# A change to a kernel

A Trainium2 kernel in raw Bass. Each change is traced through the code before it is run; then its result is given, and at the end why.

## The inputs

From the reference program:

~~~python
D_MODEL = 1024
BATCH = 1
SEQ = 128
DEPTH = 2
DEC_BATCH = 1
DEC_SEQ = 512
PAST_LEN = 128
GRID_W = 64
POS_BASE = 10000.0
N_EVEN = (DEPTH + 1) // 2
N_ODD = DEPTH // 2
N_DIR = 2
A_HEADS = 12
A_HEAD_DIM = 64
D_A = A_HEADS * A_HEAD_DIM
DECAY_LORA = 64
AAA_LORA = 64
GATE_LORA = 128
B_GROUPS = 4
B_GROUP_DIM = 64
D_B = B_GROUPS * B_GROUP_DIM
D_C = 512
CONV_WIDTH = 31
D_HEADS = 4
D_HEAD_DIM = 128
D_D = D_HEADS * D_HEAD_DIM
CHUNK = 128
N_EXPERTS = 16
D_EXPERT = 1024
EC_FACTOR = 2
RMS_EPS = 1e-6
LN_EPS = 1e-5
GN_EPS = 64e-5
kernel_name = 'hybrid_rwkv7_fnet_conformer_gmlp_ec_moe_diffusion_step'
~~~

The reference program's inputs, by name, type and shape:

~~~text
x_prompt: float32 [1, 128, 1024]
x_sample: float32 [1, 512, 1024]
state_wkv: float32 [1, 1, 2, 12, 64, 64]
c: float32 [1, 1024]
c_ctx: float32 [1024]
mod_w: float32 [2, 1024, 6144]
mod_b: float32 [2, 6144]
norm_mix: float32 [2, 1024]
norm_ffn: float32 [2, 1024]
final_norm: float32 [1024]
ev_w_in: float32 [1, 1024, 2560]
ev_w_out: float32 [1, 1024, 1024]
ev_mu_rkv: float32 [1, 3, 768]
ev_mu_wag: float32 [1, 3, 1024]
ev_w0: float32 [1, 2, 768]
ev_w1: float32 [1, 2, 1024, 64]
ev_w2: float32 [1, 2, 64, 768]
ev_a0: float32 [1, 2, 768]
ev_a1: float32 [1, 2, 1024, 64]
ev_a2: float32 [1, 2, 64, 768]
ev_g1: float32 [1, 1024, 128]
ev_g2: float32 [1, 128, 768]
ev_k_k: float32 [1, 768]
ev_k_a: float32 [1, 768]
ev_r_k: float32 [1, 12, 64]
ev_gn_w: float32 [1, 768]
ev_gn_b: float32 [1, 768]
od_w_in: float32 [1, 1024, 2048]
od_w_out: float32 [1, 1024, 1024]
od_conv_w: float32 [1, 31, 512]
od_conv_b: float32 [1, 512]
od_cln_g: float32 [1, 512]
od_cln_b: float32 [1, 512]
od_vln_g: float32 [1, 512]
od_vln_b: float32 [1, 512]
od_w_s: float32 [1, 4, 128, 128]
od_b_s: float32 [1, 4, 128]
moe_router: float32 [2, 1024, 16]
moe_router_b: float32 [2, 16]
moe_w_gate: float32 [2, 16, 1024, 1024]
moe_w_up: float32 [2, 16, 1024, 1024]
moe_w_down: float32 [2, 16, 1024, 1024]
~~~

## The kernel

This version passes the check below. Parts that the changes do not touch are left out, as marked.

~~~python
from contextlib import ExitStack, contextmanager
import numpy as np
import concourse.bass as bass
from concourse import mybir
ALU = mybir.AluOpType
ACT = mybir.ActivationFunctionType
AX = mybir.AxisListType
F32 = mybir.dt.float32
F32R = mybir.dt.float32r
U8 = mybir.dt.uint8
U32 = mybir.dt.uint32
P = 128
D = 1024
KC = D // P
NS, NP = 512, 128
T = NS + NP
NT = T // P
ST = NS // P
SEGS = ((0, 0, NS), (1, NS, T))
HP = 6
HD = 64
# ... lines 22 to 28 left out
VEC = {}
# ... lines 30 to 35 left out
CST = {}
# ... lines 37 to 49 left out
def build(nc, t):
    ctx = ExitStack()
    with ctx:
# ... lines 53 to 56 left out
        def sem(name):
            if name.startswith(("slab", "act_done", "dve_done", "pool_done", "sp_done", "pe_done", "swdma")):
                if name not in lasting:
                    lasting[name] = ctx.enter_context(nc.semaphore(name))
                return lasting[name]
            if name not in passing:
                passing[name] = scope[-1].enter_context(nc.semaphore(name))
            return passing[name]
# ... lines 65 to 132 left out
        def keep_route_bias(dve):
# ... lines 134 to 136 left out
            dve.tensor_tensor(route_bias[:, 0:ST], bcast(got[:, 0], 1, ST), bcast(br, 1, ST), ALU.add).then_inc(dve_done, 1)
            dve.tensor_tensor(route_bias[:, ST], got[:, 1], br, ALU.add).then_inc(dve_done, 1)
# ... lines 139 to 141 left out
        def make_diag(pool, l):
            pool.wait_ge(sem("router_read"), 1).then_inc(sem("router_read"), -1)
            for r in range(2):
                pool.tensor_tensor(diag[:, r], bcast(ident, 1, KC), bcast(gain[:, 2 * l + 1, :, r], 2, P), ALU.mult).then_inc(pool_done, 1)
            pool.wait_ge(pool_done, 2).then_inc(pool_done, -2)
# ... lines 147 to 194 left out
        def V(name, a=0, b=None):
            lo, hi = VEC[name]
            return vec[:, lo + a:(lo + b) if b is not None else hi]
        def C(name):
            lo, hi = CST[name]
            return cst[:, lo:hi] if hi <= NKEEP else work["tables"][:, lo - NKEEP:hi - NKEEP]
# ... lines 201 to 215 left out
        for name in [f"slab{n}" for n in range(8)] + ["slab_free"] + ["act_done", "dve_done", "pool_done", "sp_done", "pe_done"]:
            sem(name)
        act_done, dve_done, pool_done, sp_done = (sem(e + "_done") for e in ("act", "dve", "pool", "sp"))
        @contextmanager
        def mixer_memory(layer):
            with ExitStack() as mem:
# ... lines 222 to 224 left out
                m8 = mem.enter_context(nc.sbuf_tensor(f"m8_{layer}", [P, LEVELS, 2, 2 * HD], U8))
# ... lines 226 to 313 left out
        PAIR0 = (NT * 2 * 2 * 4 * P + NT * 2 * 2 * 2 * HD + NT * 2 * 2 * HD, NT * 2 * 2 * 4 * P + NT * 2 * 2 * 2 * HD + NT * 2 * 2 * HD + KC * 3 * P + 2 * P)
# ... lines 315 to 372 left out
        def opening():
# ... lines 374 to 388 left out
            m32 = spare[:, D + 2 * T:D + 2 * T + LEVELS * 4 * HD]
# ... lines 390 to 392 left out
            with stage() as block:
# ... lines 394 to 419 left out
                def _(pool):
                    pool.memset(mean1024[:, :], 1.0 / D).then_inc(pool_done, 1)
                    pool.memset(mean512[:, :], 1.0 / 512).then_inc(pool_done, 1)
                    pool.memset(ones[:, :], 1.0).then_inc(pool_done, 1)
                    for n, v in enumerate((RMS_EPS, LN_EPS, GN_EPS)):
                        pool.memset(eps[:, n:n + 1], v).then_inc(pool_done, 1)
                    pool.wait_ge(pool_done, 6).then_inc(pool_done, -6)
# ... lines 427 to 431 left out
                    for c in range(KC):
                        g = x[:, c, 0:NS].rearrange("p (r w) -> p r w", w=64)
                        pos = bcast(row[:, c], 2, 64) if c < 4 else bcast(col[:, c - 4], 1, 8)
                        pool.tensor_tensor(g, g, pos, ALU.add).then_inc(pool_done, 1)
                        pool.wait_ge(pool_done, 1).then_inc(pool_done, -1)
# ... lines 437 to 439 left out
                    pool.tensor_copy(work["m8"][:, :, :, :].rearrange("p l z n -> p (l z n)"), m32).then_inc(pool_done, 1)
                    pool.wait_ge(pool_done, 1).then_inc(pool_done, -1)
                @block.tensor
                def _(pe):
# ... lines 444 to 457 left out
                    def along_tokens(m):
                        for tt in range(ST):
                            for k in range(2):
                                pe.matmul(pair(1 + m)[:, 0:NS], utok[:, tt, m, k], dfs[:, tt, k], start=tt + k == 0, stop=(tt, k) == (ST - 1, 1))
                        for k in range(2):
                            last = pe.matmul(pair(1 + m)[:, NS:T], utok[:, ST, m, k], dfp[:, k], start=k == 0, stop=k == 1)
# ... lines 464 to 508 left out
                    def done(*names):
                        act.wait_ge(act_done, 1).then_inc(act_done, -1)
                        for name in names:
                            act.sem_inc(sem(name), 1)
# ... lines 513 to 542 left out
                    def done(n=1):
                        dve.wait_ge(dve_done, n).then_inc(dve_done, -n)
# ... lines 545 to 600 left out
        def even_heads():
# ... lines 602 to 604 left out
            xx = ca(NT, 2, 2, 2, HD)
            yw = ca(NT, 2, 2, HD)
            us = Carve(ca.at - NT * 4 * HD)(2, NT, P)
# ... lines 608 to 619 left out
            s0 = ca(2, NT, P)
# ... lines 621 to 626 left out
            ec = ca(2, NT)
            ctr = ca(NT)
            stin = ca(2, HD)
            sout = ca(2, HD)
            stmp = ca(2, P)
            ecc = ca(2, NT)
# ... lines 633 to 641 left out
            invT = lambda g, z, hh, lo, hi: xx[lo:hi, g, z, 0, hh]
            inv = lambda g, z, hh, lo, hi: xx[lo:hi, g, 1 - z, 1, hh]
            slotT = lambda z, hh: z * 2 * HD + hh * HD
            slotN = lambda z, hh: (1 - z) * 2 * HD + hh * HD
# ... lines 646 to 648 left out
            s0f = s0.rearrange("p z t n -> p (z t) n")
# ... lines 650 to 653 left out
            def cells_of(ap, j):
                return ap[:, j:NT + ST - j:NT + ST - 1 - 2 * j]
            steps = [[(0, j), (1, ST - 1 - j)] + ([(0, ST), (1, ST)] if j == 0 else []) for j in range(ST)]
            with stage() as block:
                @block.sync
                def _(sp):
                    wv, w2v = wqkv, wlow
                    stv = t["state"].rearrange("z q p v -> q p z v")
# ... lines 662 to 670 left out
                    def load_state(i):
                        sp.dma_start(stin, stv[bass.ds(i, 1)].rearrange("a p z v -> p (a z) v")).then_inc(sem("state_in"), 16)
# ... lines 673 to 680 left out
                    with sp.Fori(0, HP - 1) as i:
# ... lines 682 to 685 left out
                        sp.wait_ge(sem("state_free"), 1).then_inc(sem("state_free"), -1)
# ... lines 687 to 696 left out
                    sp.wait_ge(sem("state_free"), 1).then_inc(sem("state_free"), -1)
# ... lines 698 to 705 left out
                def _(pe):
                    HALF = ((0, HD), (HD, P))
# ... lines 708 to 712 left out
                                last = pe.matmul(pair(q)[:, a:b], win[:, c, s], h[:, c, a:b], start=c == 0, stop=c == KC - 1)
                        if chunks[-1] == KC - 1:
                            last.then_inc(sem("e_ready"), 1)
                    def low_ranks(s, places):
                        for a, b in halves:
                            for z, q in enumerate(places):
                                last = pe.matmul(pair(q)[:, a:b], w2[z * HD:z * HD + HD, s], lora[z * HD:z * HD + HD, s, a:b], start=True, stop=True)
                                if b == T:
                                    last.then_inc(sem("e_ready"), 1)
                    def knorm(q):
                        pe.wait_ge(sem("sq_ready"), 1).then_inc(sem("sq_ready"), -1)
                        for a, b in halves:
                            last = pe.matmul(pair(q)[:, a:b], headones, kk[:, a:b], start=True, stop=True)
                        last.then_inc(sem("e_ready"), 1)
                    def bonus():
                        pe.wait_ge(sem("bonus_in"), 1).then_inc(sem("bonus_in"), -1)
                        for a, b in halves:
                            last = pe.matmul(pair(1)[:, a:b], headones, shf[:, 0, a:b], start=True, stop=True)
                        last.then_inc(sem("bonus_sum"), 1)
                    def take_weights():
                        pe.wait_ge(sem("win_in"), 64).then_inc(sem("win_in"), -64)
                    FILL = {
                        1: (lambda: slot_read(),),
                        2: (lambda: slot_read(), lambda: low_ranks(1, (0, 1))),
                        3: (lambda: slot_read(), lambda: project(Q, 0, (0, 1, 2))),
                        4: (lambda: project(Q, 0, (3, 4, 5)),),
                        5: (lambda: slot_read(), lambda: knorm(1), lambda: project(Q, 0, (6, 7))),
                        6: (lambda: slot_read(2), lambda: project(VV, 0, (0, 1))),
                        7: (lambda: project(VV, 0, (2, 3)),),
                        8: (lambda: project(VV, 0, (4, 5)),),
                        9: (lambda: project(VV, 0, (6,)),),
                        10: (lambda: project(VV, 0, (7,)),),
                    }
                    def ahead(n):
                        for piece in FILL.get(n, ()):
                            piece()
                    def y_variance():
                        pe.wait_ge(sem("ysq_ready"), 1).then_inc(sem("ysq_ready"), -1)
                        for a, b in halves:
# ... lines 752 to 758 stand in the diff
                                lo, hi = hh * HD, hh * HD + HD
                                last = pe.matmul(ps[:, bank, q * P + lo:q * P + hi], mat[:, tt, z, hh, 2], vtok[:, tt, lo:hi], start=False, stop=hh == 1)
                        last.then_inc(sem("r_ready"), 1)
                    def heads(following):
                        n = 0
                        for tt in range(NT):
                            if tt in QUERY_ENDS[:-1]:
                                pe.wait_ge(sem("feat_ready"), 1).then_inc(sem("feat_ready"), -1)
                            for z in range(2):
                                if n == 2:
                                    pe.wait_ge(sem("ymean_read"), 1).then_inc(sem("ymean_read"), -1)
                                if n >= 4:
                                    pe.wait_ge(sem("mat_read"), 2).then_inc(sem("mat_read"), -2)
                                for k, src in enumerate((nb, kp)):
                                    for hh in range(2):
                                        lo, hi = hh * HD, hh * HD + HD
                                        last = pe.matmul(ps[:, 4 + (n + 2 + hh) % 4, k * 256:(k + 1) * 256], src[lo:hi, z, tt], ar[lo:hi, z, tt], start=True, stop=True)
                                last.then_inc(sem("mat_ready"), 2)
                                n += 2
                            if tt == 0:
                                pe.wait_ge(sem("gate_read"), 1).then_inc(sem("gate_read"), -1)
                            if tt >= 2:
                                pe.wait_ge(sem("tok_copied"), 1).then_inc(sem("tok_copied"), -1)
                            for z in range(2):
                                pe.transpose(ps[:, tt % 2, z * P:(z + 1) * P], nb[:, z, tt], ident)
                                last = pe.transpose(ps[:, tt % 2, (2 + z) * P:(3 + z) * P], kp[:, z, tt], ident)
                            last.then_inc(sem("tok_ready"), 1)
                            if tt == 0:
                                bonus()
                            if tt == 3:
                                pe.wait_ge(sem("bonus_read"), 1).then_inc(sem("bonus_read"), -1)
                                for k in range(NT):
                                    last = pe.transpose(pair(1)[:, k * P:(k + 1) * P], rkv[:, VV, k * P:(k + 1) * P], ident)
                                last.then_inc(sem("vtok_ready"), 1)
                        pe.wait_ge(sem("vtok_copied"), 1).then_inc(sem("vtok_copied"), -1)
                        y_variance()
                        pe.wait_ge(sem("mat_read"), 4).then_inc(sem("mat_read"), -4)
                        pe.sem_inc(sem("mat_masked"), 1)
                        pe.wait_ge(sem("tok_copied"), 2).then_inc(sem("tok_copied"), -2)
# ... lines 798 to 803 left out
                        def correct(q):
# ... lines 805 to 808 left out
                            if q < NT:
                                for k, (lo, hi) in enumerate(HALF):
                                    to, te = HALF[1 - k]
                                    pe.matmul(ps[to:te, zb, 0:4 * HD].rearrange("p (u n) -> p u n", u=4), eye64[lo:hi],
                                              mat[lo:hi, g, :, :, 0, lo:hi].rearrange("p z h n -> p (z h) n"), start=True, stop=True)
                            for z in range(2):
                                for hh in range(2):
                                    if q >= NT:
                                        for lo, hi in HALF:
                                            pe.matmul(ps[lo:hi, zb, slotT(z, hh):slotT(z, hh) + HD], yw[lo:hi, g, z, hh], invT(g, z, hh, lo, hi), start=True, stop=True)
                                    for k, (lo, hi) in enumerate(HALF):
                                        if q >= NZ - NT and k == z:
                                            continue
                                        to, te = HALF[1 - k] if q >= NT else (lo, hi)
                                        lhs, rhs = (invT(g, z, hh, lo, hi), yw[lo:hi, g, z, hh]) if q >= NT else (mat[lo:hi, g, z, hh, 0, lo:hi], eye64[lo:hi])
                                        last = pe.matmul(ps[to:te, zb + 1, slotN(z, hh):slotN(z, hh) + HD], lhs, rhs, start=True, stop=True)
                            last.then_inc(sem("z_ready"), 1)
                        def middle(u):
# ... lines 827 to 829 left out
                            for z in range(2):
                                for hh in range(2):
                                    for k, (lo, hi) in enumerate(HALF):
                                        to, te = HALF[1 - k]
                                        at = (z * 2 + hh) * HD
                                        last = pe.matmul(ps[to:te, 2 + u % 2, at:at + HD], mat[lo:hi, g, z, hh, 0, lo:hi], inv(g, z, hh, lo, hi), start=True, stop=True)
                            last.then_inc(sem("yw_ready"), 1)
                        def corner_middle(u):
# ... lines 838 to 840 left out
                            for hh in range(2):
                                for z, (lo, hi) in enumerate(HALF):
                                    to, te = HALF[1 - z]
                                    last = pe.matmul(ps[lo:hi, 2 + u % 2, hh * HD:(hh + 1) * HD], mat[lo:hi, g, z, hh, 0, to:te], inv(g, z, hh, lo, hi), start=True, stop=True)
                            last.then_inc(sem("yw_ready"), 1)
                        def corner(g):
                            upto("yw_copied", NZ - NT + g + 1)
                            first, end, bank = CORNERS[g >= CORNERS[1][0]]
                            for hh in range(2):
                                for z, (lo, hi) in enumerate(HALF):
                                    at = (g - first) * P + hh * HD
                                    last = pe.matmul(ps[lo:hi, bank, at:at + HD], yw[lo:hi, g, 0, hh], invT(g, z, hh, lo, hi), start=True, stop=True)
                            if g == end - 1:
                                last.then_inc(sem("corner_ready"), 1)
                        for q in range(NZ + 2):
# ... lines 856 to 861 left out
                            if q == NZ:
                                if following:
# ... lines 864 to 870 left out
                            if following and q == 2:
                                take_weights()
                            if following and q % 3 == 2 and q < 3 * KC:
# ... lines 874 to 877 left out
                        if following:
# ... lines 879 to 883 left out
                        for j, cells in enumerate(steps):
                            if j:
                                old_state(j, 6)
                                if following:
                                    ahead(3 * j)
                                pe.wait_ge(sem("r_copied"), 1).then_inc(sem("r_copied"), -1)
                            for q, (z, tt) in enumerate(cells):
                                for hh in range(2):
                                    lo, hi = hh * HD, hh * HD + HD
                                    last = pe.matmul(ps[:, 7, q * P + lo:q * P + hi], mat[:, tt, z, hh, 0], rs[:, q, lo:hi], start=True, stop=True)
                            last.then_inc(sem("u_ready"), 1)
                            if following:
                                ahead(3 * j + 1)
                            if not following:
                                keep_busy(pe, 5, 3)
                            pe.wait_ge(sem("u_copied"), 1).then_inc(sem("u_copied"), -1)
                            if j == ST - 1:
                                break
                            if j == 1:
                                pe.wait_ge(sem("s_read"), 1).then_inc(sem("s_read"), -1)
                            for q, (z, tt) in enumerate(cells):
                                pe.matmul(ps[:, 4, q * P:(q + 1) * P], tokm[:, tt, 2 + z], vtok[:, tt], start=True, stop=False)
                                last = pe.matmul(ps[:, 4, q * P:(q + 1) * P], tokm[:, tt, z], us[:, z, tt], start=False, stop=True)
                            last.then_inc(sem("s_ready"), 1)
                            if not following:
                                keep_busy(pe, 5, 5)
                            if following:
                                ahead(3 * j + 2)
                        for tt in range(NT):
                            for z in range(2):
                                last = pe.matmul(pair(3)[:, tt * P:(tt + 1) * P], s0[:, z, tt], ar[:, z, tt, 1], start=z == 0, stop=False)
                            if following and tt + 1 in QUERY_ENDS[1:]:
                                last.then_inc(sem("ar_read"), 1)
                            for z in range(2):
                                for hh, (lo, hi) in enumerate(HALF):
                                    pe.matmul(pair(3)[lo:hi, tt * P:(tt + 1) * P], us[:, z, tt, lo:hi], mat[:, tt, z, hh, 1], start=False, stop=False)
                            if tt == 0:
                                pe.wait_ge(sem("mat_joined"), 1).then_inc(sem("mat_joined"), -1)
                            for hh, (lo, hi) in enumerate(HALF):
                                last = pe.matmul(pair(3)[lo:hi, tt * P:(tt + 1) * P], vtok[:, tt, lo:hi], mat[:, tt, 0, hh, 3], start=False, stop=True)
                        last.then_inc(sem("y_ready"), 1)
                        if following:
                            slot_read()
                        pe.wait_ge(sem("wg_in"), 16).then_inc(sem("wg_in"), -16)
                        for a, b in halves:
                            last = pe.matmul(pair(0)[:, a:b], wg, lora[:, 2, a:b], start=True, stop=True)
                        last.then_inc(sem("gate_ready"), 1)
                        pe.wait_ge(sem("y_sbuf"), 1).then_inc(sem("y_sbuf"), -1)
                        for a, b in halves:
# ... lines 933 to 941 stand in the diff
                                out_chunk(pe, 1, c, c == 0, False)
                    def slabs(a, b):
                        for n in range(a, b):
                            mod_slab(pe, n)
                    pe.wait_ge(sem("slab4"), 64).then_inc(sem("slab4"), -64)
                    project(K, 0, range(KC))
                    low_ranks(0, (1, 2))
                    slabs(18, 19)
                    slot_read(2)
                    low_ranks(1, (0, 1))
                    slabs(19, 20)
                    slot_read()
                    knorm(2)
                    slot_read()
                    project(Q, 0, range(KC))
                    slabs(20, 21)
                    slot_read()
                    project(VV, 1, range(KC))
                    slabs(21, 2 * PARTS)
                    slot_read(3)
                    mod_turn(pe, PARTS - EARLY, 5)
                    for i in range(HP - 1):
                        heads(True)
                    heads(False)
                @block.scalar
                def _(act):
                    def done(*names):
                        act.wait_ge(act_done, 1).then_inc(act_done, -1)
                        for name in names:
                            act.sem_inc(sem(name), 1)
                    def copy_raw(s, q, *names):
                        act.wait_ge(sem("e_ready"), 1).then_inc(sem("e_ready"), -1)
                        if s == VV:
                            act.wait_ge(sem("r_shifted"), 1).then_inc(sem("r_shifted"), -1)
                        act.activation(proj[:, place[s]], pair(q), ACT.Copy).then_inc(act_done, 1)
                        done("raw_ready", "e_read", *names)
                    def decay_tanh(z, lw=lw, q=None):
                        if z == 0:
                            act.wait_ge(sem("hv_act"), 1).then_inc(sem("hv_act"), -1)
                        act.wait_ge(sem("e_ready"), 1).then_inc(sem("e_ready"), -1)
# ... lines 982 to 1017 left out
                    def y_root():
                        act.wait_ge(sem("yvar_ready"), 1).then_inc(sem("yvar_ready"), -1)
                        act.activation(root, pair(1), ACT.Sqrt, scale=1.0 / HD, bias=eps[:, 2:3]).then_inc(act_done, 1)
                        done("yroot_ready")
                    def heads(following):
# ... lines 1023 to 1033 left out
                        for u in range(NZ):
                            g, w = u % NT, 4 * HD if u < NZ - NT else 2 * HD
                            act.wait_ge(sem("yw_ready"), 1).then_inc(sem("yw_ready"), -1)
                            act.activation(yw[:, g].rearrange("p z h n -> p (z h n)")[:, 0:w], ps[:, 2 + u % 2, 0:w], ACT.Copy).then_inc(sem("yw_copied"), 1)
                            if u == 3 * KC:
                                act.wait_ge(sem("tail_done"), 1).then_inc(sem("tail_done"), -1)
                                if following:
                                    copy_raw(K, 0)
                        for first, end, bank in CORNERS:
                            n = end - first
                            act.wait_ge(sem("corner_ready"), 1).then_inc(sem("corner_ready"), -1)
                            act.activation(mat[0:HD, first:end, 0, :, 0, HD:P], ps[0:HD, bank, 0:n * P].rearrange("p (t h n) -> p t h n", t=n, h=2), ACT.Copy).then_inc(act_done, 1)
                            act.activation(mat[HD:P, first:end, 1, :, 0, 0:HD], ps[HD:P, bank, 0:n * P].rearrange("p (t h n) -> p t h n", t=n, h=2), ACT.Copy).then_inc(act_done, 1)
                            act.wait_ge(act_done, 1).then_inc(act_done, -1)
                            done("corner_copied")
                        if following:
                            decay_tanh(0, q=2)
                        for j, cells in enumerate(steps):
                            if j:
                                copy_r(j, 6)
                            if following and j == ST - 1:
                                act.sem_inc(sem("states_read"), 1)
                            if following and j == 1:
# ... lines 1057 to 1062 left out
                            if j == 0:
                                act.activation(us[:, :, ST], ps[:, 7, 2 * P:4 * P].rearrange("p (u n) -> p u n", u=2), ACT.Copy).then_inc(act_done, 1)
                                act.wait_ge(act_done, 1).then_inc(act_done, -1)
                            done("u_copied")
                            if following:
# ... lines 1068 to 1075 left out
                                if j == ST - 1:
                                    copy_raw(VV, 0, "win_free")
                        if following:
# ... lines 1079 to 1081 left out
                        done("y_sbuf", *(() if following else ("mat_free",)))
                        if following:
# ... lines 1084 to 1090 left out
                        if not following:
                            y_root()
                    copy_raw(K, 0)
                    decay_tanh(0, q=1)
                    decay_tanh(1, (lw0, bon), 2)
                    icl_tanh(0, 0)
                    icl_tanh(1, 1)
                    k_squares()
                    rel_done()
                    exps(0)
                    k_root(2)
                    rel_done()
                    exps(1)
                    copy_raw(Q, 0)
                    copy_raw(VV, 1, "win_free")
                    copy_rows(act)
                    act.wait_ge(sem("ahead_done"), 1).then_inc(sem("ahead_done"), -1)
                    act.sem_inc(sem("gate_read"), 1)
                    act.sem_inc(sem("gate_copied"), 1)
                    copy_bonus()
                    act.activation(ysq, rkv[:, VV], ACT.Square).then_inc(act_done, 1)
                    done("ysq_ready")
                    for i in range(HP - 1):
                        heads(True)
                    heads(False)
                @block.gpsimd
                def _(pool):
                    pool.memset(s0, 0.0).then_inc(pool_done, 1)
                    pool.memset(gnv, 0.0).then_inc(pool_done, 1)
                    pool.wait_ge(pool_done, 2).then_inc(pool_done, -2)
                    pool.sem_inc(sem("s0_zero"), 1)
                    with pool.Fori(0, HP) as i:
                        for s in (K, Q, VV):
                            src, out = proj[:, place[s]], shf[:, place[s]]
                            pool.wait_ge(sem("raw_ready"), 1).then_inc(sem("raw_ready"), -1)
                            pool.tensor_tensor(out[:, 1:T - 1], src[:, 0:T - 2], src[:, 2:T], ALU.add).then_inc(pool_done, 1)
                            pool.wait_ge(pool_done, 1).then_inc(pool_done, -1)
                            pool.tensor_copy(out[:, 0:NS + 1:NS], src[:, 1:NS + 2:NS]).then_inc(pool_done, 1)
                            pool.tensor_copy(out[:, NS - 1:T:NP], src[:, NS - 2:T - 1:NP]).then_inc(pool_done, 1)
                            pool.wait_ge(pool_done, 2).then_inc(pool_done, -2)
                            pool.sem_inc(sem("shf_ready"), 1)
                        pool.wait_ge(sem("invT_free"), 2).then_inc(sem("invT_free"), -2)
# ... lines 1133 to 1138 stand in the diff
                        pool.sem_inc(sem("mat_joined"), 1)
                @block.vector
                def _(dve):
                    def done(n=1):
                        dve.wait_ge(dve_done, n).then_inc(dve_done, -n)
                    def col(name, k=0):
                        n = HPV[name] + k
                        return hv[:, n:n + 1]
                    def vectors():
                        dve.wait_ge(sem("hpv_in"), 16).then_inc(sem("hpv_in"), -16)
                        dve.tensor_copy(hv[:, 0:NHPV], hpv).then_inc(dve_done, 1)
                        dve.tensor_scalar(hv[:, 12:16], hpv[:, 3:7], 0.5, None, ALU.mult).then_inc(dve_done, 1)
                        dve.tensor_scalar(hv[:, 16:17], hpv[:, 8:9], -1.0, 1.0, ALU.mult, ALU.add).then_inc(dve_done, 1)
                        done(3)
                        dve.sem_inc(sem("hv_act"), 1)
                        dve.sem_inc(sem("hpv_free"), 1)
                    def decay(z, lw=lw):
                        dve.wait_ge(sem("lw_ready"), 1).then_inc(sem("lw_ready"), -1)
                        dve.tensor_scalar(lw[z], lw[z], -EXPH / 2, -EXPH / 2, ALU.mult, ALU.add).then_inc(dve_done, 1)
                        done()
                        for tt in range(NT):
                            dve.tensor_tensor_scan(rel[:, z, tt, 1:P + 1], ones[:, :], lw[z][:, tt * P:(tt + 1) * P], 0.0, ALU.mult, ALU.add).then_inc(dve_done, 1)
                        done(NT)
                        dve.tensor_scalar(ctr, rel[:, z, :, P], 0.5, None, ALU.mult).then_inc(dve_done, 1)
                        done()
                        dve.tensor_tensor(rel[:, z, :, 1:P + 1], rel[:, z, :, 1:P + 1], bcast(ctr, 2, P), ALU.subtract).then_inc(dve_done, 1)
                        dve.tensor_scalar(rel[:, z, :, 0], ctr, -1.0, None, ALU.mult).then_inc(dve_done, 1)
                        done(2)
                        dve.sem_inc(sem("rel_ready"), 1)
                    def shift(s):
                        src, out = proj[:, place[s]], shf[:, place[s]]
                        dve.wait_ge(sem("shf_ready"), 1).then_inc(sem("shf_ready"), -1)
                        dve.scalar_tensor_tensor(out, out, 0.5, src, ALU.mult, ALU.subtract).then_inc(dve_done, 1)
                        done()
                        dve.scalar_tensor_tensor(rkv[:, s], out, col("mu", s), src, ALU.mult, ALU.add).then_inc(dve_done, 1)
                        done()
                        if s == K:
                            dve.sem_inc(sem("k_ready"), 1)
                            dve.sem_inc(sem("k_shifted"), 1)
# ... lines 1178 to 1193 left out
                    def key_features(z):
# ... lines 1195 to 1204 left out
                        dve.tensor_copy(ec[:, z], eN[:, z, :, 0]).then_inc(dve_done, 1)
# ... lines 1206 to 1217 left out
                    def key_queries(following):
                        if following:
# ... lines 1220 to 1223 left out
                    def queries(k, following):
                        a, b = QUERY_ENDS[k], QUERY_ENDS[k + 1]
                        if following:
                            dve.wait_ge(sem("ar_read"), 1).then_inc(sem("ar_read"), -1)
                        for z in range(2):
                            dve.tensor_tensor(ar[:, z, a:b, 1], tiles(rkv[:, Q])[:, a:b], fr[z][:, a:b], ALU.mult).then_inc(dve_done, 1)
                        done(2)
                        dve.sem_inc(sem("feat_ready"), 1)
                        if k == len(QUERY_ENDS) - 2:
                            dve.sem_inc(sem("invT_free"), 2 if following else 1)
                    def y_centred():
                        dve.wait_ge(sem("ymean_ready"), 1).then_inc(sem("ymean_ready"), -1)
                        dve.scalar_tensor_tensor(yc, pair(2), -1.0 / HD, ysb, ALU.mult, ALU.add).then_inc(dve_done, 1)
                        done()
                        dve.sem_inc(sem("yc_ready"), 1)
                    def y_rate(k):
                        if k == 0:
                            dve.wait_ge(sem("yroot_ready"), 1).then_inc(sem("yroot_ready"), -1)
                        dve.reciprocal(root[:, k * 160:(k + 1) * 160], root[:, k * 160:(k + 1) * 160]).then_inc(dve_done, 1)
                        done()
                    def y_scaled():
                        dve.tensor_tensor(yc, yc, root, ALU.mult).then_inc(dve_done, 1)
                        done()
                    def y_shifted():
                        dve.tensor_scalar(yc, yc, gnv[:, 0:1], gnv[:, 1:2], ALU.mult, ALU.add).then_inc(dve_done, 1)
                        done()
                        dve.tensor_tensor(yc, yc, bon, ALU.add).then_inc(dve_done, 1)
                        done()
                    def y_gated(slot):
                        dve.wait_ge(sem("gate_copied"), 1).then_inc(sem("gate_copied"), -1)
                        dve.tensor_tensor(mix[:, slot].rearrange("p a n -> p (a n)"), yc, gate, ALU.mult).then_inc(dve_done, 1)
                        done()
                    def bonus():
                        dve.wait_ge(sem("bonus_copied"), 1).then_inc(sem("bonus_copied"), -1)
                        dve.tensor_tensor(bon, shf[:, 0], rkv[:, VV], ALU.mult).then_inc(dve_done, 1)
                        dve.tensor_copy(gnv, hv[:, HPV["gn_w"]:HPV["gn_w"] + 2]).then_inc(dve_done, 1)
                        done(2)
                    def tail(n, i):
                        if n < 4:
                            y_rate(n)
                        elif n == 4:
                            y_scaled()
                        elif n == 5:
                            y_shifted()
                        elif n == 6:
                            y_gated(slice(i, i + 1))
# ... lines 1270 to 1286 stand in the diff
                            for z in range(2):
                                for hh in range(2):
# ... lines 1289 to 1296 stand in the diff
                            dve.wait_ge(sem("z_ready"), 1).then_inc(sem("z_ready"), -1)
                            dve.copy_predicated(xx[:, g].rearrange("p z k h n -> p z k (h n)"), bcast(lv[:, q // NT], 2, 2),
                                                ps[:, zbank(q):zbank(q) + 2, 0:4 * HD].rearrange("p k (z n) -> p z k n", z=2)).then_inc(sem("x_new") if q < NZ - NT else dve_done, 1)
                            if q >= NZ - NT:
                                done()
                                dve.sem_inc(sem("x_new"), 1)
                            if q % 3 == 2 and q < 3 * KC:
                                tail(q // 3, i)
                        for lo, hi in ((0, HD), (HD, P)):
                            for g in range(NT):
                                dve.tensor_copy(mat[lo:hi, g, :, :, 0, lo:hi], xx[P - hi:P - lo, g, :, 0]).then_inc(dve_done, 1)
                        done(2 * NT)
                        dve.sem_inc(sem("blocks_copied"), 1)
                        def advance(j):
                            dve.wait_ge(sem("s_ready"), 1).then_inc(sem("s_ready"), -1)
                            if j == 0:
                                dve.wait_ge(sem("sout_free"), 1).then_inc(sem("sout_free"), -1)
                            dve.tensor_tensor(stmp[:, 0:2], ps[:, 4, 0:2 * P].rearrange("p (u n) -> p u n", u=2), cells_of(s0f, j), ALU.add).then_inc(dve_done, 1)
                            done()
                            for z, nx in ((0, j + 1), (1, ST - 2 - j)):
                                dve.scalar_tensor_tensor(s0[:, z, nx], stmp[:, z], ecc[:, z, nx:nx + 1], headones, ALU.mult, ALU.mult).then_inc(dve_done, 1)
                            done(2)
                            dve.sem_inc(sem("s0_ready"), 1)
                            if j == 0:
                                for hh in range(2):
                                    lo, hi = hh * HD, hh * HD + HD
                                    for z in range(2):
                                        dve.tensor_scalar(sout[lo:hi, z], ps[lo:hi, 4, (2 + z) * P + lo:(2 + z) * P + hi], ec[lo:hi, z, ST:ST + 1], None, ALU.mult).then_inc(dve_done, 1)
                                done(4)
                                dve.sem_inc(sem("sout_ready"), 1)
                                dve.sem_inc(sem("s_read"), 1)
                        if following:
                            vectors()
                            shift(K)
                            decay(0)
                        advance(0)
                        if following:
                            decay(1)
                            key_features(0)
                        advance(1)
                        if following:
                            key_features(1)
                            normed_k()
                        advance(2)
                        if following:
                            norm_features(0)
                            norm_features(1)
                            shift(Q)
                            key_queries(True)
# ... lines 1346 to 1355 stand in the diff
                            y_scaled()
                            y_shifted()
                            y_gated(slice(0, 1))
                    dve.wait_ge(sem("s0_zero"), 1).then_inc(sem("s0_zero"), -1)
                    vectors()
                    shift(K)
                    decay(0)
                    decay(1, (lw0, bon))
                    key_features(0)
                    key_features(1)
                    normed_k()
                    norm_features(0)
                    norm_features(1)
                    shift(Q)
                    key_queries(False)
                    for k in range(2):
                        queries(k, False)
                    shift(VV)
                    bonus_input()
                    take_mods(dve, EARLY, PARTS, 5)
                    dve.sem_inc(sem("ymean_read"), 1)
                    for l, n in ((0, 1), (1, 0), (1, 1)):
                        take_gain(dve, l, n)
                    for i in range(HP - 1):
                        heads(i, True)
                    heads(HP - 1, False)
        def out_proj(l):
            with stage() as block:
                @block.sync
                def _(sp):
                    load_router(sp, l)
                    sp.dma_start(x[:, :, :], t["xsave"].rearrange("(c p) n -> p c n", p=P)).then_inc(sem("x_back"), 16)
                    load_raw(sp, l, 0, 0)
                    sp.wait_ge(sem("first_out_used"), 1).then_inc(sem("first_out_used"), -1)
                    for n in range(1, RAW):
                        load_raw(sp, l, 0, n)
                @block.tensor
                def _(pe):
                    for m in range(KC):
                        if m < 2:
# ... lines 1396 to 1445 left out
        def routing(l):
# ... lines 1447 to 1466 left out
            def route_pool(pool):
# ... lines 1468 to 1472 left out
                pool.memset(zero, 0.0).then_inc(pool_done, 1)
                pool.wait_ge(pool_done, 1).then_inc(pool_done, -1)
                pool.sem_inc(sem("zero_ready"), 1)
            def route_tensor(pe):
                def turn_x(n):
# ... lines 1478 to 1480 left out
                    for k in range(4):
                        c = 4 * (n % 2) + k
                        last = pe.matmul(ps[:, n % 4, k * P:(k + 1) * P], x[:, c, tt * P:(tt + 1) * P], diag[:, tt // ST, c], start=True, stop=True)
# ... lines 1484 to 1490 left out
                pe.matmul(ps[PR, 4, 0:P], aff[:, ST], ident, start=True, stop=True, tile_position=(0, 64))
# ... lines 1492 to 1524 left out
                def done(n=1):
                    dve.wait_ge(dve_done, n).then_inc(dve_done, -n)
# ... lines 1527 to 1869 left out
        def odd_mixer():
# ... lines 1871 to 1901 left out
            with stage() as block:
# ... lines 1903 to 2121 left out
                def _(pool):
                    pool.memset(xp, 0.0).then_inc(pool_done, 1)
                    pool.wait_ge(pool_done, 1).then_inc(pool_done, -1)
# ... lines 2125 to 2239 left out
def _constants():
    p = np.arange(P)
    cst = np.zeros((P, NCST), np.float32)
    def put(name, a):
        lo, hi = CST[name]
        cst[:, lo:hi] = np.asarray(a, np.float32).reshape(P, hi - lo)
    put("ident", np.eye(P))
    put("headones", (p[:, None] // HD == p[None, :] // HD))
# ... lines 2248 to 2250 left out
    two = np.eye(2)
# ... lines 2252 to 2262 left out
    put("eye64", np.tile(np.eye(HD), (2, 1)))
    put("sel", np.tile(np.eye(32)[:, 0:20], (4, 1)))
    m8 = np.zeros((P, LEVELS, 2, HD), np.float32)
    si, ti = s % HD, np.arange(HD)[None, :]
    for lev in range(LEVELS):
        b = 2 ** lev
        same = (si // (2 * b) == ti // (2 * b)) & (si // b != ti // b)
# ... lines 2270 to 2274 left out
        both = np.stack([np.cos(a), np.sin(a)], axis=1) / np.sqrt(n * 64.0)
# ... lines 2276 to 2278 left out
def kernel(**inputs):
# ... lines 2280 to 2294 left out
    arrays = {
# ... lines 2296 to 2298 left out
        "state": a["state_wkv"][0, 0].transpose(0, 1, 3, 2).reshape(2, HP, P, HD),
# ... lines 2300 to 2311 left out
    t["st_out"] = nc.dram_tensor("out_state", (2, HP, P, HD), F32, kind="ExternalOutput").ap()
# ... lines 2313 to 2318 left out
    state = np.asarray(r["out_state"]).reshape(2, 2 * HP, HD, HD).transpose(0, 1, 3, 2)
    return np.ascontiguousarray(y[NS:])[None], np.ascontiguousarray(y[:NS])[None], np.ascontiguousarray(state)[None, None]
~~~

## The check

Each version is built for the chip and then run in the instruction-level simulator with its race detector on. The run must end, and the outputs must be finite and agree with the reference within bounds. A version can fail by a data race, a semaphore race, a deadlock, NaN or inf, wrong values, a read of memory that it has not written, or a refusal by the build. The simulator fills memory that was never written with NaN and refuses most reads of bytes that still belong to an earlier tile.

## Change 1, to the kernel above

~~~diff
--- before.py
+++ after.py
@@ -752,7 +752,8 @@
                             last = pe.matmul(pair(1)[:, a:b], headones, ysq[:, a:b], start=True, stop=True)
                         last.then_inc(sem("yvar_ready"), 1)
                     def old_state(j, bank):
-                        pe.wait_ge(sem("s0_ready"), 1).then_inc(sem("s0_ready"), -1)
+                        state = sem("s0_ready") if j else sem("s0_old")
+                        pe.wait_ge(state, 1).then_inc(state, -1)
                         for q, (z, tt) in enumerate(steps[j]):
                             pe.matmul(ps[:, bank, q * P:(q + 1) * P], ar[:, z, tt, 0], s0[:, z, tt], start=True, stop=False)
                             for hh in range(2):
@@ -933,9 +934,10 @@
                             last = pe.matmul(pair(2)[:, a:b], headones, ysb[:, a:b], start=True, stop=True)
                         last.then_inc(sem("ymean_ready"), 1)
                         if not following:
-                            y_variance()
                             pe.wait_ge(sem("slab0"), 16).then_inc(sem("slab0"), -16)
                             for c in EARLY_OUT:
+                                if c == 2:
+                                    y_variance()
                                 out_chunk(pe, 0, c, c == 0, False)
                             pe.wait_ge(sem("ymean_read"), 1).then_inc(sem("ymean_read"), -1)
                             for c in EARLY_OUT:
@@ -1133,6 +1135,16 @@
                         pool.tensor_copy(xx.rearrange("p g z k h n -> p (g z k h) n"), bcast(eye64, 1, NT * 8)).then_inc(pool_done, 1)
                         pool.wait_ge(pool_done, 1).then_inc(pool_done, -1)
                         pool.sem_inc(sem("invT_reset"), 1)
+                        pool.wait_ge(sem("state_in"), 16).then_inc(sem("state_in"), -16)
+                        for lo, hi in ((0, HD), (HD, P)):
+                            pool.tensor_scalar(s0[lo:hi, 0, 0, lo:hi], stin[lo:hi, 0], ec[lo:hi, 0, 0:1], None, ALU.mult).then_inc(pool_done, 1)
+                            pool.tensor_scalar(s0[lo:hi, 1, ST - 1, lo:hi], stin[lo:hi, 1], ec[lo:hi, 1, ST - 1:ST], None, ALU.mult).then_inc(pool_done, 1)
+                        pool.wait_ge(pool_done, 4).then_inc(pool_done, -4)
+                        pool.tensor_tensor(ecc[:, 0, 1:ST], ec[:, 0, 0:ST - 1], ec[:, 0, 1:ST], ALU.mult).then_inc(pool_done, 1)
+                        pool.tensor_tensor(ecc[:, 1, 0:ST - 1], ec[:, 1, 0:ST - 1], ec[:, 1, 1:ST], ALU.mult).then_inc(pool_done, 1)
+                        pool.wait_ge(pool_done, 2).then_inc(pool_done, -2)
+                        pool.sem_inc(sem("s0_old"), 1)
+                        pool.sem_inc(sem("state_free"), 1)
                         pool.wait_ge(sem("mat_masked"), 1).then_inc(sem("mat_masked"), -1)
                         pool.tensor_tensor(mat[:, :, 0, :, 3], mat[:, :, 0, :, 3], mat[:, :, 1, :, 3], ALU.add).then_inc(pool_done, 1)
                         pool.wait_ge(pool_done, 1).then_inc(pool_done, -1)
@@ -1270,17 +1282,6 @@
                         else:
                             bonus()
                             dve.sem_inc(sem("tail_done"), 1)
-                    def old_states():
-                        dve.wait_ge(sem("state_in"), 16).then_inc(sem("state_in"), -16)
-                        for hh in range(2):
-                            lo, hi = hh * HD, hh * HD + HD
-                            dve.tensor_scalar(s0[lo:hi, 0, 0, lo:hi], stin[lo:hi, 0], ec[lo:hi, 0, 0:1], None, ALU.mult).then_inc(dve_done, 1)
-                            dve.tensor_scalar(s0[lo:hi, 1, ST - 1, lo:hi], stin[lo:hi, 1], ec[lo:hi, 1, ST - 1:ST], None, ALU.mult).then_inc(dve_done, 1)
-                        dve.tensor_tensor(ecc[:, 0, 1:ST], ec[:, 0, 0:ST - 1], ec[:, 0, 1:ST], ALU.mult).then_inc(dve_done, 1)
-                        dve.tensor_tensor(ecc[:, 1, 0:ST - 1], ec[:, 1, 0:ST - 1], ec[:, 1, 1:ST], ALU.mult).then_inc(dve_done, 1)
-                        done(6)
-                        dve.sem_inc(sem("s0_ready"), 1)
-                        dve.sem_inc(sem("state_free"), 1)
                     def heads(i, following):
                         n = 0
                         for tt in range(NT):
@@ -1289,8 +1290,6 @@
                                     dve.wait_ge(sem("mat_ready"), 1).then_inc(sem("mat_ready"), -1)
                                     dve.tensor_tensor(mat[:, tt, z, hh].rearrange("p k n -> p (k n)"), ps[:, 4 + (n + 2) % 4], tri[:, z], ALU.mult).then_inc(sem("mat_read"), 1)
                                     n += 1
-                            if tt == 0:
-                                old_states()
                         dve.wait_ge(sem("invT_reset"), 1).then_inc(sem("invT_reset"), -1)
                         for q in range(NZ):
                             g = q % NT
@@ -1346,10 +1345,9 @@
                             shift(VV)
                             bonus_input()
                             queries(0, True)
+                            queries(1, True)
                         y_centred()
                         dve.sem_inc(sem("ymean_read"), 1)
-                        if following:
-                            queries(1, True)
                         if not following:
                             for k in range(4):
                                 y_rate(k)
~~~

### Trace

1. Hunks in order.
 - PE `old_state`: the j=0 call waits on `s0_old` instead of `s0_ready`.
 - PE end of last head: `y_variance()` (banks of `pair(1)`, `ysq`, `yvar_ready`) moves inside the `EARLY_OUT` loop, at `c == 2`.
 - Pool: after `invT_reset`, waits `state_in`, writes two corners of `s0` and `ecc` from `stin` and `ec`, raises `s0_old` and `state_free`.
 - DVE: `old_states` and its call at `tt == 0` go.
 - DVE: `queries(1, True)` moves ahead of `y_centred()`, so `feat_ready` and `invT_free` rise earlier.

2. Counts for `s0_old` and `s0_ready`. Per head the pool raises `s0_old` once. DVE `advance(0)`, `advance(1)`, `advance(2)` raise `s0_ready` three times. PE runs `old_state` for j=1,2,3 on `s0_ready`. The j=0 call site is left out, but the old code had four raises and needed four waits, so it takes the one `s0_old`. Both balance over HP=6 heads, and `s0_ready` now has increments from `advance` only.

3. Does the pool read `ec` after it is written? `ec[:, z]` is written by DVE in `key_features(z)`. The pool reads it after `pool.wait_ge(sem("invT_free"), 2)`. On the first trip DVE gives 1 at the end of `queries(1, False)`, after both `key_features`; the other 1 comes from a left-out line, but a wait for 2 needs both. On later trips DVE gives 2 from `queries(1, True)`, again after `key_features(0)` and `(1)` of the coming head. The read is ordered on each trip.

4. Can DVE overwrite `ec` while the pool still reads it? In `heads(i, True)`, `key_features(0)` stands after `advance(0)`, which waits `s_ready`. PE raises that only after its j=0 state work, hence after `s0_old`. The pool raises `s0_old` after `pool.wait_ge(pool_done, 4)` and `(pool_done, 2)`. The chain pool, PE, DVE covers `ec`, and also the reads of `ecc[:, z, nx:nx+1]` and `cells_of(s0f, 0)` in `advance(0)`.

5. Does the early pool write hit `s0` while PE still reads the previous head's? The y loop reads `s0[:, z, tt]` for tt=0..4. The removed call was protected by `mat_ready` of the next head. Now the pool depends on `queries(1, True)`, which takes the second `ar_read`. PE attaches `ar_read` to the z=1 `s0` matmul when `tt + 1 in QUERY_ENDS[1:]`. The last end must be NT=5 for `ar` to be covered, so the second increment sits on tt=4, z=1, the final reader of `s0`. The Trainium skill's TensorE page says matmuls start and complete in program order, so all ten reads are over. DVE's own last reads of `s0` and `ecc` (`advance(2)`) finish behind `done` before this. The write is safe with the moved call too.

6. Does the same early `invT_free` let the pool reset `xx` too soon? The readers shown are PE `corner`, `middle`, `corner_middle` and `correct`, and DVE's copies to `mat` closed by `done(2 * NT)`. All precede the second `ar_read`. `us` is carved at `ca.at - NT * 4 * HD`, 2·5·128 = 1280 elements, exactly `yw` (5·2·2·64 = 1280); it does not reach back into `xx`, so the y matmuls' reads of `us` are untouched. Where `ysb` lies is left out; no printed line puts it in `xx`.

7. `queries(1, True)` before `y_centred`: can DVE block PE? The second `ar_read` needs PE through tt=4, which passes `mat_joined` at tt=0. The pool raises that after `mat_masked`, which PE raised before its correction loop. Nothing there needs `ymean_read`. PE then waits `y_sbuf`, from ScalarE. DVE next takes `ymean_ready`. `feat_ready` can stand at 2 and is taken in two single waits; the next head's n=0 matmuls use banks 6 and 7, and n=2 with banks 4 and 5 still waits `ymean_read`. No cycle and no PSUM overlap appears.

8. `state_in` and `state_free`: one DMA of 16 per head, one pool wait of 16, one `state_free` after completed reads of `stin`. DVE needs only `invT_reset`, raised before the pool's new wait, so a late state load cannot stop DVE there. The SP waits on `state_free` number five in the loop and one after; the pool supplies six.

9. Pool neighbours and legality. All operands are SBUF, which the pool may access. The two halves start at partitions 0 and 64. The skill's GPSIMD page warns that consecutive Pool instructions do not join the cores; the corner writes and `ecc` products write different bytes, each on its own partitions, and no new instruction reads another's result. The `xx` copy before and the `mat` add after are fenced by waits. `s0` off-diagonal blocks keep the pool's initial zeros, as `headones` masks later writes. `ecc` ranges 1:4 and 0:3 match `nx` = 1,2,3 and 2,1,0.

10. Last head. If `EARLY_OUT` lacks 2, the last `yvar_ready` never rises; `EARLY_OUT` is left out, though `c == 0` as start flag indicates low chunk numbers in it. The chunks before 2 now read `mix` without `ysq_ready` ahead. Are those `mix` writes ordered? Tail writes of slot 5 occur in DVE's q loop, before `advance`, whose `s_ready`/`s0_ready` exchange PE has already passed. Bank choice of `out_chunk` is left out; part 1 waits `ymean_read`, which fits `pair(2)`, and `y_variance` uses `pair(1)`. The partial sum spanning it only suffers if both share a bank, and previously `pair(1)` had to stay intact for ScalarE's `y_root` after the chunks were issued, so part 0 already could not use it. `slab0` does not rest on the variance in any printed line.

11. Weighing: the riskiest access is the pool's early write to `s0`, closed by the second `ar_read` on the last `s0` matmul and carried by `invT_free`. The residual risk is the unseen `EARLY_OUT` and the placement of `ysb`. The forecast is a pass.

Verdict before the run: it passes the check (chance of passing: 82 in 100).

### Result

The version passed the check. It also gave the right result on a Trainium2 chip.

## Why change 1 passed

A near version failed with a data race:

~~~text
RaceCondition: Serialization hazard (Pool instruction with Q7 core 0 reading SBUF partitions 64-79 then Pool instruction with Q7 core 4 reading SBUF partitions 64-79): the earlier instruction is Pool instruction #37 and engine Pool is only synchronized with Pool instructions through #32 when the current instruction issues; two Q7 cores both reading, or both writing, the same 16 SBUF partitions at the same time can corrupt data and hang the Pool engine (seen on trn2 hardware). Make the Pool engine wait for the earlier instruction's completion before it issues the current one.
Earlier instruction:
[cut]
~~~

From that version to this one:

~~~diff
--- before.py
+++ after.py
@@ -1140,7 +1140,8 @@
                             pool.tensor_scalar(s0[lo:hi, 0, 0, lo:hi], stin[lo:hi, 0], ec[lo:hi, 0, 0:1], None, ALU.mult).then_inc(pool_done, 1)
                             pool.tensor_scalar(s0[lo:hi, 1, ST - 1, lo:hi], stin[lo:hi, 1], ec[lo:hi, 1, ST - 1:ST], None, ALU.mult).then_inc(pool_done, 1)
+                        pool.wait_ge(pool_done, 4).then_inc(pool_done, -4)
                         pool.tensor_tensor(ecc[:, 0, 1:ST], ec[:, 0, 0:ST - 1], ec[:, 0, 1:ST], ALU.mult).then_inc(pool_done, 1)
                         pool.tensor_tensor(ecc[:, 1, 0:ST - 1], ec[:, 1, 0:ST - 1], ec[:, 1, 1:ST], ALU.mult).then_inc(pool_done, 1)
-                        pool.wait_ge(pool_done, 6).then_inc(pool_done, -6)
+                        pool.wait_ge(pool_done, 2).then_inc(pool_done, -2)
                         pool.sem_inc(sem("s0_old"), 1)
                         pool.sem_inc(sem("state_free"), 1)
~~~

The easiest place to break is inside the block moved to the Pool engine. The last two `pool.tensor_scalar` calls use `lo:hi` of 64:128. Q7 cores are counted from the operand's start partition, so core 0 serves partitions 64-79. The next `pool.tensor_tensor(ecc[:, 0, 1:ST], ...)` starts at partition 0, so core 4 serves 64-79.

The GPSIMD page says consecutive Pool instructions are no barrier between cores. The message adds the deciding rule: two cores both reading, or both writing, the same 16 partitions is a hazard, even with no data dependence. Here `pool.wait_ge(pool_done, 4).then_inc(pool_done, -4)` completes all four scalings before either `ecc` product issues.

The near version lacked that line and waited for 6 at the end. Its message names core 0 and then core 4, both reading 64-79. The pair is likely a 64:128 scaling and the first `ecc` product, since #37 is not mapped to a line.

The other changes of start partition are safe. The `xx` copy before the block is closed by a wait for 1. The scalings at 0:64 and 64:128 share no partition. The wait for 2 ends the block. The removed `old_states` needed only one `done(6)`, because VectorE has no Q7 cores.

The trace in hindsight. The trace reached the pass without the rule that decides this block. Step 9 is false in "each on its own partitions": the 64:128 scalings and the full-width `ecc` products both read and write partitions 64-127, through different cores. Distinct written bytes and no read of another's result do not close that hazard. Step 4 quotes the wait for 4, but only as part of the completion before `s0_old`. No other step's conclusion was found false. Step 5's argument on early writes to `s0` holds with ten reads. Step 3 (the other `invT_free`), step 4 (the j=0 call), step 6 (`ysb`) and step 10 (`EARLY_OUT`, banks) leaned on left-out lines. The simulator and chip passes show no failure there in the runs made.

To carry over. When vector work moves to the Pool engine, compare the start partitions of neighbouring instructions: where different Q7 cores reach the same 16 partitions, look for a completion wait between them, even if they share no bytes.
